# A change to a kernel

A Trainium2 kernel in Tile for eight cores. Each change is traced through the code before it is run; then its result is given, and at the end why.

## The inputs

From the reference program:

~~~python
D_MODEL = 1024
BATCH = 1
SEQ = 128
DEPTH = 2
DEC_BATCH = 1
DEC_SEQ = 256
PAST_LEN = 128
GRID_W = 64
N_ATTN_LAYERS = (DEPTH + 1) // 2
N_FOURIER_LAYERS = DEPTH // 2
HEAD_DIM = 64
ATTN_WIDTH = D_MODEL // 2
N_HEADS = ATTN_WIDTH // HEAD_DIM
N_KV_HEADS = N_HEADS // 4
KV_GROUPS = N_HEADS // N_KV_HEADS
KV_WIDTH = N_KV_HEADS * HEAD_DIM
WINDOW = 128
Q_BLOCK = 128
POOL_WINDOWS = (2, 4, 8, 16)
POOL_GROUPS = len(POOL_WINDOWS)
POOL_WIDTH = D_MODEL // 2
POOL_GROUP_DIM = POOL_WIDTH // POOL_GROUPS
MIX_IN_A = ATTN_WIDTH + 2 * KV_WIDTH + POOL_WIDTH
MIX_OUT_A = ATTN_WIDTH + POOL_WIDTH
FOURIER_GROUPS = 4
FOURIER_WIDTH = D_MODEL
FOURIER_GROUP_DIM = FOURIER_WIDTH // FOURIER_GROUPS
N_EXPERT_GROUPS = 4
EXPERTS_PER_GROUP = 4
N_EXPERTS = N_EXPERT_GROUPS * EXPERTS_PER_GROUP
TOP_K = 2
D_EXPERT = D_MODEL // 2
ROPE_THETA = 10000.0
EPS = 1e-6
NEG = -1e30
kernel_name = "hybrid_dit_window_pool_fourier_hmoe_step"
~~~

The reference program's inputs, by name, type and shape, before any split over the cores:

~~~text
x_prompt: bfloat16 [1, 128, 1024]
x_sample: bfloat16 [1, 256, 1024]
cache_k: bfloat16 [1, 1, 128, 2, 64]
cache_v: bfloat16 [1, 1, 128, 2, 64]
c: bfloat16 [1, 1024]
c_ctx: bfloat16 [1024]
ada_w: bfloat16 [2, 1024, 6144]
ada_b: bfloat16 [2, 6144]
norm_mix: bfloat16 [2, 1024]
norm_ffn: bfloat16 [2, 1024]
a_w_in: bfloat16 [1, 1024, 1280]
a_q_norm: bfloat16 [1, 64]
a_k_norm: bfloat16 [1, 64]
a_sink: bfloat16 [1, 8]
pool_w: bfloat16 [1, 4, 128, 128]
pool_scale: bfloat16 [1, 512]
a_w_out: bfloat16 [1, 1024, 1024]
f_w_in: bfloat16 [1, 1024, 1024]
f_w_out: bfloat16 [1, 1024, 1024]
router_g_w: bfloat16 [2, 1024, 4]
router_g_b: bfloat16 [2, 4]
router_e_w: bfloat16 [2, 1024, 16]
router_e_b: bfloat16 [2, 16]
moe_w1: bfloat16 [2, 16, 1024, 512]
moe_w3: bfloat16 [2, 16, 1024, 512]
moe_w2: bfloat16 [2, 16, 512, 1024]
~~~

## The kernel

This version passes the check below. Lines that stand in the diff are not repeated here, as marked.

~~~python
# ... lines 1 to 4 stand in the diff
from concourse.kernels.custom_comms import mesh
F32 = mybir.dt.float32
BF = mybir.dt.bfloat16
FH = mybir.dt.float16
ALU = mybir.AluOpType
ACT = mybir.ActivationFunctionType
AX = mybir.AxisListType
G8 = [list(range(8))]
EIGHT = ("core_a", "core_b", "hbm")
def input_shard_spec():
    return {
        "c": (None, EIGHT),
        "c_ctx": (EIGHT,),
        "ada_w": (None, EIGHT, None),
        "cache_k": (None, None, None, "core_a", None),
        "cache_v": (None, None, None, "core_a", None),
        "a_sink": (None, EIGHT),
        "pool_w": (None, ("core_a", "core_b"), None, "hbm"),
        "pool_scale": (None, EIGHT),
        "f_w_in": (None, None, ("core_a", "core_b")),
        "moe_w1": (None, EIGHT, None, None),
        "moe_w3": (None, EIGHT, None, None),
        "moe_w2": (None, EIGHT, None, None),
    }
def _constants():
# ... lines 30 to 44 stand in the diff
    rot = np.zeros((128, 128))
    for p in range(128):
        d = p % 64
        pos = (t // 64) if d < 32 else (t % 64)
        i = d % 32
        a = pos * fr[i % 16]
        cos[p], sin[p] = np.cos(a), np.sin(a)
        if i < 16:
            rot[p + 16, p] = -1.0
# ... lines 54 to 60 stand in the diff
            n = np.arange(T)
            lo = np.clip(n - w // 2, 0, T)
            hi = np.clip(n + w // 2, 0, T)
            m = ((n[None, :] >= lo[:, None]) & (n[None, :] < hi[:, None])) / (hi - lo)[:, None]
            return (m - np.eye(T)).T
        ms = mat(256).reshape(2, 128, 256).transpose(1, 0, 2).reshape(128, 512)
        pool.append(np.concatenate([mat(128), ms], 1))
    f["pool"] = np.stack(pool).astype(fh)
    n = np.arange(256)
    an = 2 * np.pi * (np.outer(n, n) % 256) / 256
    cc, sc = np.cos(an) / 16, np.sin(an) / 16
    ch = []
    for h in range(2):
        m = np.concatenate([cc[:, h * 128 : h * 128 + 128], sc[:, h * 128 : h * 128 + 128]], 1)
        ch.append(m.reshape(2, 128, 256).transpose(1, 0, 2).reshape(128, 512))
# ... lines 76 to 98 stand in the diff
        return sb.tile(shape, dt, name=name, tag=tag or name)
    def e_(name, shape, dt=F32, tag=None):
        return scratch[0].tile(shape, dt, name=name, tag=tag or name)
    def w_(name, shape, dt=F32):
        return wp.tile(shape, dt, name=name)
    def bank(shape, dt=F32):
# ... lines 105 to 233 stand in the diff
        P.tensor_copy(e[:, :, 0:16], src[:, :, 0:1].to_broadcast([128, 8, 16]))
        P.tensor_copy(e[:, :, 16:48], src[:, :, 1:2].to_broadcast([128, 8, 32]))
# ... lines 236 to 290 stand in the diff
    vu = e_("vu", [128, 3, 192], FH)
    for i in range(3):
        b = bank([128, 192])
        for k in range(8):
            mm(b[:], h0[:, k, i * 128 : i * 128 + 128], wvu[:, k, :], k == 0, k == 7)
# ... lines 296 to 302 stand in the diff
    mm(pb[:, 128:384], vu[:, 1, 64:192], poolm[:, 128:384], True, False)
    mm(pb[:, 128:384], vu[:, 2, 64:192], poolm[:, 384:640], False, True)
    pooled = e_("pooled", [128, 384], FH)
    S.copy(pooled[:], pb[:])
# ... lines 307 to 313 stand in the diff
        n = 128 if i == 0 else 384
        s = bank([128, n])
        if i == 0:
# ... lines 317 to 323 stand in the diff
        nm = w_("nm", [128, 1])
        V.tensor_scalar(nm[:], m[:], snk[:], -1.0, ALU.max, ALU.mult)
        pe = w_("pe", [128, 384], FH)
        den = w_("den", [128, 1])
        esk = w_("esk", [128, 1])
        S.activation(pe[:, 0:n], s[:], ACT.Exp, bias=nm[:], accum_out=den[:])
        S.activation(esk[:], snk[:], ACT.Exp, bias=nm[:])
# ... lines 331 to 337 stand in the diff
        (V.tensor_copy if i % 2 else S.copy)(pT[:, i, 0:n], b[:, 0:n])
        o = ob[0:64, i * 128 : i * 128 + 128]
        if i == 0:
            mm(o, vu[:, 0, 0:64], pT[:, 0, 0:128])
        else:
            mm(o, vu[:, 1, 0:64], pT[:, i, 0:128], True, False)
# ... lines 344 to 397 stand in the diff
            for r in range(8):
                mm(o[:, j, :], w[:, r, j * 128 : j * 128 + 128], src[:, r, :], r == 0, r == 7)
        return o
    def norm_mod(x, gs, sh, nm, f32=False):
        q = w_("nsq", [128, 8, 48], BF)
        S.activation(q[:], x[:], ACT.Square)
        a = w_("na", [128, 8, 48])
        P.tensor_tensor(a[:], x[:], gs[:], ALU.mult)
        b = bank([128, 48])
# ... lines 407 to 413 stand in the diff
        hf = None
        if f32:
            hf = t_("hf" + nm, [128, 8, 48])
            P.tensor_tensor(hf[:], a[:], sh[:], ALU.add)
        return h16, hf
    def route(l, hf):
        b = bank([48, 20])
        mm(b[:], one1[:], brf[l][:], True, False)
        for k in range(8):
            mm(b[:], hf[:, k, :], wrf[l][:, k, :], False, k == 7)
        L = w_("rL", [48, 20])
        V.tensor_copy(L[:], b[:])
        gm = w_("rgm", [48, 1])
        V.tensor_reduce(gm[:], L[:, 0:4], AX.X, ALU.max)
        ngm = w_("rngm", [48, 1])
        V.tensor_scalar(ngm[:], gm[:], -1.0, None, ALU.mult)
        eg = w_("reg", [48, 4])
        gsum = w_("rgs", [48, 1])
        S.activation(eg[:], L[:, 0:4], ACT.Exp, bias=ngm[:], accum_out=gsum[:])
        pen = w_("rpen", [48, 4])
        V.tensor_scalar(pen[:], L[:, 0:4], gm[:], -1.0, ALU.is_ge, ALU.add)
        lm = w_("rlm", [48, 4, 4])
        V.scalar_tensor_tensor(lm[:], pen[:].unsqueeze(2).to_broadcast([48, 4, 4]), 1e30, L[:, 4:20].rearrange("p (a b) -> p a b", a=4), ALU.mult, ALU.add)
        t8 = w_("rt8", [48, 8])
        lf = lm[:].rearrange("p a b -> p (a b)")
        V.max(t8[:], lf)
        nm1 = w_("rnm", [48, 1])
        V.tensor_scalar(nm1[:], t8[:, 0:1], -1.0, None, ALU.mult)
        e = w_("re", [48, 16])
        S.activation(e[:], lf, ACT.Exp, bias=nm1[:])
        es = w_("res", [48, 16])
        ssum = w_("rss", [48, 1])
        V.scalar_tensor_tensor(es[:], lf, t8[:, 1:2], e[:], ALU.is_ge, ALU.mult, accum_out=ssum[:])
        V.tensor_tensor(ssum[:], ssum[:], gsum[:], ALU.mult)
        V.reciprocal(ssum[:], ssum[:])
# ... lines 449 to 571 stand in the diff
~~~

## The check

Each version is built for the chip and then run in the instruction-level simulator with its race detector on. The run must end, and the outputs must be finite and agree with the reference within bounds. A version can fail by a data race, a semaphore race, a deadlock, NaN or inf, wrong values, a read of memory that it has not written, or a refusal by the build. The simulator fills memory that was never written with NaN and refuses most reads of bytes that still belong to an earlier tile. Tile gives a tile its slot at its first write; tiles of one tag take their slots in the order in which the code first writes them, while other ready work may be reordered; a deadlock over slots is found when the kernel is built.

## Change 1, to the kernel above

~~~diff
--- before.py
+++ after.py
@@ -1,4 +1,5 @@
 import numpy as np
+from contextlib import ExitStack
 import ml_dtypes
 import concourse.bass as bass
 from concourse import mybir
@@ -30,15 +31,13 @@
     f = {}
     bf, fh = ml_dtypes.bfloat16, np.float16
     eye = np.eye(128, dtype=np.float32)
-    f["idb"] = eye.astype(bf)
-    f["idh"] = eye.astype(fh)
     t = np.arange(256)
     band = np.where(np.abs(t[:, None] - t[None, :]) <= 128, 0.0, -1e30)
-    f["band"] = band.reshape(2, 128, 256).transpose(1, 0, 2).astype(bf)
-    blk = np.zeros((128, 128), np.float32)
-    blk[:64, :64] = 1
-    blk[64:, 64:] = 1
-    f["blk"] = blk.astype(bf)
+    band = band.reshape(2, 128, 256).transpose(1, 0, 2).reshape(128, 512)
+    blk2 = np.zeros((128, 2), np.float32)
+    blk2[:64, 0] = 1
+    blk2[64:, 1] = 1
+    f["kb"] = np.concatenate([eye, band, blk2], 1).astype(bf)
     fr = 10000.0 ** (-np.arange(16, dtype=np.float64) / 16)
     cos = np.zeros((128, 256))
     sin = np.zeros((128, 256))
@@ -54,7 +53,9 @@
         else:
             rot[p - 16, p] = 1.0
     f["rope"] = np.stack([cos, sin], 1).astype(np.float32)
-    f["rot"] = rot.astype(np.float32)
+    tri = (np.arange(128)[:, None] < np.arange(128)[None, :]).astype(np.float32)
+    iota = np.tile(1000.0 + np.arange(128), (128, 1))
+    f["kh"] = np.concatenate([eye, tri, iota, rot], 1).astype(fh)
     pool = []
     for w in (2, 4, 8, 16):
         def mat(T):
@@ -76,23 +77,28 @@
     f["chan"] = np.stack(ch).astype(fh)
     a1 = 2 * np.pi * (np.outer(n[:128], n[:128]) % 128) / 128
     r1 = 1 / np.sqrt(128.0)
-    pr = np.concatenate([np.cos(a1) * r1, -np.sin(a1) * r1], 1)
-    sm = np.stack([cc, -sc], 0).reshape(2, 2, 128, 256).transpose(2, 0, 1, 3).reshape(128, 1024)
-    f["dft"] = np.concatenate([pr, sm], 1).astype(fh)
+    tok = np.array([(0, 16 * r + t) if t < 16 else (1, 32 * r + t - 16) for r in range(8) for t in range(48)])
+    D = np.zeros((2, 384, 384))
+    for st, (cm, sm) in enumerate(((np.cos(a1) * r1, np.sin(a1) * r1), (cc, sc))):
+        ix = np.where(tok[:, 0] == st)[0]
+        D[0][np.ix_(ix, ix)] = cm[np.ix_(tok[ix, 1], tok[ix, 1])]
+        D[1][np.ix_(ix, ix)] = -sm[np.ix_(tok[ix, 1], tok[ix, 1])]
+    f["dft"] = D.reshape(2, 3, 128, 384).transpose(2, 1, 0, 3).reshape(128, 2304).astype(fh)
     return f
 def kernel(tc, ins, outs):
     nc = tc.nc
     C = {k: nc.inline_tensor(v, name="cst_" + k) for k, v in _constants().items()}
     pid = nc.sync.partition_id()
-    from contextlib import ExitStack
     with ExitStack() as st:
         sb = st.enter_context(tc.sbuf_pool(name="sb", bufs=1))
         wp = st.enter_context(tc.sbuf_pool(name="wp", bufs=2))
         ps = st.enter_context(tc.psum_pool(name="ps", bufs=8))
+        st.enter_context(tc.manual_schedule(engines={mybir.EngineType.SP}))
         _body(nc, tc, ins, outs, C, pid, sb, wp, ps, st)
 def _body(nc, tc, ins, outs, C, pid, sb, wp, ps, st):
     V, S, P, T = nc.vector, nc.scalar, nc.gpsimd, nc.tensor
     dma = nc.sync.dma_start
+    I32 = mybir.dt.int32
     early_cm = tc.sbuf_pool(name="early", bufs=1)
     scratch = [early_cm.__enter__()]
     def t_(name, shape, dt=F32, tag=None):
@@ -105,129 +111,137 @@
         return ps.tile(shape, dt, name="bk")
     def mm(out, lhsT, rhs, start=True, stop=True):
         T.matmul(out, lhsT, rhs, start=start, stop=stop)
-    def const(name, shape, dt, src=None, al=None):
-        x = (al or t_)(name, shape, dt)
-        s = C[name][:] if src is None else src
-        if len(shape) == 3 and len(s.shape) == 2:
-            s = s.rearrange("p (a b) -> p a b", a=shape[1])
-        dma(out=x[:], in_=s)
-        return x
-    eps = t_("eps", [128, 1])
-    V.memset(eps[:], 1e-6)
-    tl = t_("tl", [128, 1])
-    S.activation(tl[:], eps[:], ACT.Ln)
-    def rsq(out, in_, scale, p=128):
-        S.activation(out, in_, ACT.Ln, scale=scale, bias=eps[0:p, :])
-        S.activation(out, out, ACT.Exp, scale=-0.5)
+    queue = []
+    def bulk(out, in_):
+        i = dma(out=out, in_=in_).ins
+        if len(queue) >= 2:
+            tc.add_manual_dep(i, queue[-2].name, mybir.DependencyInfo(mybir.DependencyClass.Sync, mybir.DependencyReason.DATA), reason="pace")
+        queue.append(i)
+    def bcast(out, in_, **kw):
+        with tc.collective(replica_groups=G8, shared_outs=[out], sems=1) as cc:
+            (sem,) = cc.sems
+            cc.remote_dma_broadcast_einops(out, in_, remote_sem=sem, **kw)
+            cc.wait_inc(sem, 16, acquire=[out])
+    def rsq(out, in_, scale, shape):
+        m = w_("rq_m", shape)
+        y = out
+        u = w_("rq_u", shape)
+        V.tensor_scalar(m[:], in_, scale, 1e-6, ALU.mult, ALU.add)
+        V.tensor_scalar(y.bitcast(I32), m[:].bitcast(I32), 1, None, ALU.logical_shift_right)
+        V.tensor_scalar(y.bitcast(I32), y.bitcast(I32), -1, 0x5F3759DF, ALU.mult, ALU.add)
+        for _ in range(2):
+            V.tensor_tensor(u[:], y, y, ALU.mult)
+            V.scalar_tensor_tensor(u[:], u[:], -0.5, m[:], ALU.mult, ALU.mult)
+            V.scalar_tensor_tensor(y, u[:], 1.5, y, ALU.add, ALU.mult)
     cT = t_("cT", [128, 2], BF)
     dma(out=cT[:, 0:1], in_=ins["c_ctx"][:].rearrange("(p a) -> p a", a=1))
     dma(out=cT[:, 1:2], in_=ins["c"][0].rearrange("(p a) -> p a", a=1))
     ada = {}
-    def load_ada(l, i):
-        ada[l, i] = t_("ada%d%d" % (l, i), [128, 3072], BF, ("w1_10", "w3_10")[i])
-        if l == 0 and i == 0:
-            dma(out=ada[l, i][:, 0:2048], in_=ins["ada_w"][l, :, 0:2048])
-        else:
-            dma(out=ada[l, i][:], in_=ins["ada_w"][l, :, i * 3072 : i * 3072 + 3072])
-    load_ada(0, 0)
+    ada[0, 0] = t_("ada00", [128, 3072], BF, "w1_10")
+    ada[0, 1] = t_("ada01", [128, 3072], BF, "w3_10")
+    dma(out=ada[0, 0][:, 0:2048], in_=ins["ada_w"][0, :, 0:2048])
     xt = e_("xt", [128, 3, 1024], BF)
     dma(out=xt[:, 0, :], in_=ins["x_prompt"][0])
-    dma(out=xt[:, 1:3, :], in_=ins["x_sample"][0].rearrange("(a p) d -> p a d", p=128))
+    xs = ins["x_sample"][0].rearrange("(a p) d -> p a d", p=128)
+    dma(out=xt[:, 1, :], in_=xs[:, 0])
+    dma(out=xt[:, 2, :], in_=xs[:, 1])
+    kh = t_("kh", [128, 512], FH)
+    dma(out=kh[:], in_=C["kh"][:])
+    idh, tri, iota, rot = (kh[:, 128 * i : 128 * i + 128] for i in range(4))
     rows = e_("rows", [128, 128], BF)
     dma(out=rows[0:96, :], in_=ins["ada_b"].rearrange("l (c p) -> (l c) p", p=128))
     dma(out=rows[96:112, :], in_=ins["norm_mix"].rearrange("l (c p) -> (l c) p", p=128))
     dma(out=rows[112:128, :], in_=ins["norm_ffn"].rearrange("l (c p) -> (l c) p", p=128))
-    idb = const("idb", [128, 128], BF)
-    idh = const("idh", [128, 128], FH)
+    kb = t_("kb", [128, 642], BF)
+    dma(out=kb[:], in_=C["kb"][:])
+    idb, band, blk2 = kb[:, 0:128], kb[:, 128:640].rearrange("p (a b) -> p a b", a=2), kb[:, 640:642]
     win = ins["a_w_in"][0].rearrange("(k p) n -> p k n", p=128)
     wqk = e_("wqk", [128, 8, 128], BF)
     wvu = e_("wvu", [128, 8, 192], BF)
     wkv = e_("wkv", [128, 8, 256], BF)
-    dma(out=wqk[:, :, 0:64], in_=win[:, :, bass.ds(pid * 64, 64)])
-    dma(out=wqk[:, :, 64:128], in_=win[:, :, bass.ds((pid // 4) * 64 + 512, 64)])
-    dma(out=wvu[:, :, 0:64], in_=win[:, :, bass.ds((pid // 4) * 64 + 640, 64)])
-    dma(out=wvu[:, :, 64:192], in_=win[:, :, bass.ds((pid // 2) * 128 + 768, 128)])
+    bulk(wqk[:, :, 0:64], win[:, :, bass.ds(pid * 64, 64)])
+    bulk(wqk[:, :, 64:128], win[:, :, bass.ds((pid // 4) * 64 + 512, 64)])
+    bulk(wvu[:, :, 0:64], win[:, :, bass.ds((pid // 4) * 64 + 640, 64)])
+    bulk(wvu[:, :, 64:192], win[:, :, bass.ds((pid // 2) * 128 + 768, 128)])
+    xo = e_("xo", [48, 1024], BF)
+    dma(out=xo[0:16, :], in_=ins["x_prompt"][0, bass.ds(pid * 16, 16), :])
+    dma(out=xo[16:48, :], in_=ins["x_sample"][0, bass.ds(pid * 32, 32), :])
     gq = t_("gq", [128, 1], BF)
     dma(out=gq[0:64, :], in_=ins["a_q_norm"][0].rearrange("(p a) -> p a", a=1))
     dma(out=gq[64:128, :], in_=ins["a_k_norm"][0].rearrange("(p a) -> p a", a=1))
-    rope = const("rope", [128, 2, 256], F32, al=e_)
-    rot = const("rot", [128, 128], F32, al=e_)
-    blk = const("blk", [128, 128], BF, al=e_)
-    band = const("band", [128, 2, 256], BF, al=e_)
+    rope = e_("rope", [128, 2, 256])
+    dma(out=rope[:], in_=C["rope"][:])
     sink = t_("sink", [128, 1], BF)
     dma(out=sink[:], in_=ins["a_sink"][0:1, 0:1].to_broadcast([128, 1]))
     ckv = e_("ckv", [128, 2, 64], BF)
     dma(out=ckv[:, 0, :], in_=ins["cache_k"][0, 0, :, 0, :])
     dma(out=ckv[:, 1, :], in_=ins["cache_v"][0, 0, :, 0, :])
-    poolm = const("pool", [128, 640], FH, C["pool"][bass.ds(pid // 2, 1)].rearrange("a p n -> (a p) n"), al=e_)
+    poolm = e_("poolm", [128, 640], FH)
+    dma(out=poolm[:], in_=C["pool"][bass.ds(pid // 2, 1)].rearrange("a p n -> (a p) n"))
     pw = e_("pw", [128, 64], BF)
     dma(out=pw[:], in_=ins["pool_w"][0, 0])
     osc = t_("osc", [128, 1], BF)
     V.memset(osc[0:64, :], 1.0)
     dma(out=osc[64:128, :], in_=ins["pool_scale"][0].rearrange("(p a) -> p a", a=1))
-    dma(out=ada[0, 0][:, 2048:3072], in_=ins["ada_w"][0, :, 2048:3072])
-    load_ada(0, 1)
-    xo = e_("xo", [48, 1024], BF)
-    dma(out=xo[0:16, :], in_=ins["x_prompt"][0, bass.ds(pid * 16, 16), :])
-    dma(out=xo[16:48, :], in_=ins["x_sample"][0, bass.ds(pid * 32, 32), :])
+    bulk(ada[0, 0][:, 2048:3072], ins["ada_w"][0, :, 2048:3072])
+    for i in range(2):
+        bulk(ada[0, 1][:, 1536 * i : 1536 * i + 1536], ins["ada_w"][0, :, 3072 + 1536 * i : 4608 + 1536 * i])
+    bulk(wkv[:], win[:, :, 512:768])
+    kg = e_("kg", [128, 64], BF)
+    dma(out=kg[:], in_=ins["a_k_norm"][0:1, :].to_broadcast([128, 64]))
     wout = t_("wout", [128, 8, 1024], BF)
-    dma(out=wout[0:64], in_=ins["a_w_out"][0, 0:512].rearrange("(r p) n -> p r n", p=64))
-    dma(out=wout[64:128], in_=ins["a_w_out"][0, 512:1024].rearrange("(r p) n -> p r n", p=64))
+    for i in range(2):
+        for h in range(2):
+            bulk(wout[64 * i : 64 * i + 64, 4 * h : 4 * h + 4], ins["a_w_out"][0, 512 * i + 256 * h : 512 * i + 256 * h + 256].rearrange("(r p) n -> p r n", p=64))
     wr = [t_("wr%d" % l, [128, 8, 20], BF) for l in range(2)]
     br = [t_("br%d" % l, [1, 20], BF) for l in range(2)]
-    for l in range(2):
-        dma(out=wr[l][:, :, 0:4], in_=ins["router_g_w"][l].rearrange("(k p) n -> p k n", p=128))
-        dma(out=wr[l][:, :, 4:20], in_=ins["router_e_w"][l].rearrange("(k p) n -> p k n", p=128))
+    def load_router(l):
+        bulk(wr[l][:, :, 0:4], ins["router_g_w"][l].rearrange("(k p) n -> p k n", p=128))
+        bulk(wr[l][:, :, 4:20], ins["router_e_w"][l].rearrange("(k p) n -> p k n", p=128))
         dma(out=br[l][:, 0:4], in_=ins["router_g_b"][l : l + 1])
         dma(out=br[l][:, 4:20], in_=ins["router_e_b"][l : l + 1])
+    load_router(0)
     W1, W3, W2 = {}, {}, {}
-    def load_moe(l):
-        for e in range(2):
-            g = "%d%d" % ((0, 0) if (l, e) == (1, 1) else (l, e))
-            W1[l, e] = t_("w1_%d%d" % (l, e), [128, 8, 512], BF, "w1_" + g)
-            W3[l, e] = t_("w3_%d%d" % (l, e), [128, 8, 512], BF, "w3_" + g)
-            W2[l, e] = t_("w2_%d%d" % (l, e), [128, 4, 1024], BF, "w2_" + g)
-            for W, nm in ((W1, "moe_w1"), (W3, "moe_w3")):
-                for h in range(2):
-                    dma(out=W[l, e][:, 4 * h : 4 * h + 4, :], in_=ins[nm][l, e, 512 * h : 512 * h + 512].rearrange("(k p) n -> p k n", p=128))
+    def load_moe(l, e):
+        g = "%d%d" % ((0, 0) if (l, e) == (1, 1) else (l, e))
+        W1[l, e] = t_("w1_%d%d" % (l, e), [128, 8, 512], BF, "w1_" + g)
+        W3[l, e] = t_("w3_%d%d" % (l, e), [128, 8, 512], BF, "w3_" + g)
+        W2[l, e] = t_("w2_%d%d" % (l, e), [128, 4, 1024], BF, "w2_" + g)
+        for W, nm in ((W1, "moe_w1"), (W3, "moe_w3")):
             for h in range(2):
-                dma(out=W2[l, e][:, 2 * h : 2 * h + 2, :], in_=ins["moe_w2"][l, e, 256 * h : 256 * h + 256].rearrange("(k p) n -> p k n", p=128))
-    load_moe(0)
-    dma(out=wkv[:], in_=win[:, :, 512:768])
-    kg = e_("kg", [128, 64], BF)
-    dma(out=kg[:], in_=ins["a_k_norm"][0:1, :].to_broadcast([128, 64]))
+                bulk(W[l, e][:, 4 * h : 4 * h + 4, :], ins[nm][l, e, 512 * h : 512 * h + 512].rearrange("(k p) n -> p k n", p=128))
+        for h in range(2):
+            bulk(W2[l, e][:, 2 * h : 2 * h + 2, :], ins["moe_w2"][l, e, 256 * h : 256 * h + 256].rearrange("(k p) n -> p k n", p=128))
+    load_moe(0, 0)
+    load_moe(0, 1)
     sl = t_("sl", [128, 2])
-    sc = t_("sc", [128, 2, 2], FH)
-    S.activation(sl[:], cT[:], ACT.Exp, scale=-1.0)
-    V.tensor_scalar(sl[:], sl[:], 1.0, None, ALU.add)
-    V.reciprocal(sl[:], sl[:])
-    V.tensor_tensor(sl[:], sl[:], cT[:], ALU.mult)
-    V.tensor_copy(sc[:, 0, :], sl[:])
-    V.tensor_tensor(sc[:, 1, :], sl[:], sc[:, 0, :], ALU.subtract)
-    rps = bank([128, 128], BF)
-    T.transpose(rps[:], rows[:], idb[:])
+    th0 = t_("th0", [128, 2])
+    sc = t_("sc", [128, 4], FH)
+    S.activation(th0[:], cT[:], ACT.Tanh, scale=0.5)
+    V.tensor_scalar(sl[:], cT[:], 0.5, None, ALU.mult)
+    V.scalar_tensor_tensor(sl[:], th0[:], 1.0, sl[:], ALU.add, ALU.mult)
+    V.tensor_copy(sc[:, 0:2], sl[:])
+    V.tensor_tensor(sc[:, 2:4], sl[:], sc[:, 0:2], ALU.subtract)
+    M = [t_("M%d" % l, [128, 48, 2]) for l in range(2)]
     rowT = t_("rowT", [128, 128])
-    S.copy(rowT[:], rps[:])
-    M = [t_("M%d" % l, [128, 48, 2]) for l in range(2)]
     def mods(l, c0, n, tag):
-        a = bank([128, n, 2])
+        a = bank([128, n, 4])
         for i in range(n):
             q = (c0 + i) % 24
             w = ada[l, (c0 + i) // 24][:, q * 128 : q * 128 + 128]
-            mm(a[:, i, :], w, sc[:, 0, :], True, False)
-            mm(a[:, i, :], w, sc[:, 1, :], False, True)
-        snd = t_("ms" + tag, [128, n * 2])
+            mm(a[:, i, :], w, sc[:])
+        lo = t_("ml" + tag, [128, n, 2])
+        snd = t_("ms" + tag, [128, n, 2])
         rcv = t_("mr" + tag, [128, 8, n * 2])
-        V.tensor_copy(snd[:], a[:].rearrange("p n c -> p (n c)"))
-        mesh.tile_mesh_allgather_device(tc, rcv[:], snd[:], "R p f -> S p R f", replica_groups=G8)
+        S.copy(lo[:], a[:, :, 2:4])
+        V.tensor_tensor(snd[:], a[:, :, 0:2], lo[:], ALU.add)
+        bcast(rcv[:], snd[:].rearrange("p n c -> p (n c)"), repeat="R p f -> S p R f")
         m = M[l][:, c0 : c0 + n, :]
         V.tensor_reduce(m.rearrange("p n c -> p (n c)"), rcv[:].rearrange("p r f -> p f r"), AX.X, ALU.add)
         V.tensor_tensor(m, m, rowT[:, 48 * l + c0 : 48 * l + c0 + n].unsqueeze(2).to_broadcast([128, n, 2]), ALU.add)
-    def gs_of(l, v, row0, mul, nm):
+    def gs_of(l, v, row0, nm):
         g = t_(nm, [128, 8, 2])
         V.scalar_tensor_tensor(g[:], M[l][:, v * 8 : v * 8 + 8, :], 1.0, rowT[:, row0 : row0 + 8].unsqueeze(2).to_broadcast([128, 8, 2]), ALU.add, ALU.mult)
-        if mul != 1.0:
-            V.tensor_scalar(g[:], g[:], mul, None, ALU.mult)
         return g
     def expand(src, nm):
         e = t_(nm, [128, 8, 48])
@@ -236,55 +250,64 @@
         return e
     ssx = t_("ssx", [128, 3])
     junk = e_("junk", [128, 1024], BF, "h0")
+    junk2 = e_("junk2", [128, 1024], BF)
     rsx = t_("rsx", [128, 3])
     xn = e_("xn", [128, 3, 1024], FH)
     xnT = e_("xnT", [128, 8, 384], FH)
     for i in range(3):
-        S.activation(junk[:], xt[:, i, :], ACT.Square, accum_out=ssx[:, i : i + 1])
-        rsq(rsx[:, i : i + 1], ssx[:, i : i + 1], 1.0 / 1024)
+        if i == 1:
+            V.scalar_tensor_tensor(junk2[:], xt[:, i, :], 1.0, xt[:, i, :], ALU.mult, ALU.mult, accum_out=ssx[:, i : i + 1])
+        else:
+            S.activation(junk[:], xt[:, i, :], ACT.Square, accum_out=ssx[:, i : i + 1])
+    rsq(rsx[:], ssx[:], 1.0 / 1024, [128, 3])
+    for i in range(3):
         V.tensor_scalar(xn[:, i, :], xt[:, i, :], rsx[:, i : i + 1], None, ALU.mult)
+    mods(0, 0, 16, "a")
+    rps = bank([128, 128], BF)
+    T.transpose(rps[:], rows[:], idb)
+    S.copy(rowT[:], rps[:])
     for k in range(8):
         b = bank([128, 384], FH)
         for i in range(3):
-            T.transpose(b[:, i * 128 : i * 128 + 128], xn[:, i, k * 128 : k * 128 + 128], idh[:])
+            T.transpose(b[:, i * 128 : i * 128 + 128], xn[:, i, k * 128 : k * 128 + 128], idh)
         (S.copy if k % 2 else V.tensor_copy)(xnT[:, k, :], b[:])
-    xT = t_("xT", [128, 8, 48])
-    b = bank([128, 8, 48], BF)
-    for k in range(8):
-        T.transpose(b[:, k, :], xo[:, k * 128 : k * 128 + 128], idb[0:48, 0:48])
-    S.copy(xT[:], b[:])
-    mods(0, 0, 16, "a")
-    gs0 = gs_of(0, 1, 96, 1.0, "gs0")
+    gs0 = gs_of(0, 1, 96, "gs0")
     h0 = e_("h0", [128, 8, 384], FH)
     for k in range(8):
         V.tensor_scalar(h0[:, k, 0:128], xnT[:, k, 0:128], gs0[:, k, 0:1], M[0][:, k, 0:1], ALU.mult, ALU.add)
         V.tensor_scalar(h0[:, k, 128:384], xnT[:, k, 128:384], gs0[:, k, 1:2], M[0][:, k, 1:2], ALU.mult, ALU.add)
+    idf = t_("idf", [128, 128])
+    P.tensor_copy(idf[:], idh)
     gf = t_("gf", [128, 1])
-    V.tensor_scalar(gf[0:64, :], gq[0:64, :], 0.125, None, ALU.mult)
-    V.tensor_copy(gf[64:128, :], gq[64:128, :])
-    cosg = e_("cosg", [128, 256])
-    rotg = e_("rotg", [128, 128], FH)
-    V.tensor_scalar(cosg[:], rope[:, 0, :], gf[:], None, ALU.mult)
-    V.tensor_scalar(rotg[:], rot[:], gf[:], None, ALU.mult)
+    P.tensor_scalar(gf[0:64, :], gq[0:64, :], 0.125, None, ALU.mult)
+    P.tensor_copy(gf[64:128, :], gq[64:128, :])
     z = bank([128, 384])
     for k in range(8):
         mm(z[:], wqk[:, k, :], h0[:, k, :], k == 0, k == 7)
     sq = e_("sq", [128, 384], BF)
     S.activation(sq[:], z[:], ACT.Square)
-    ss = bank([128, 384])
-    mm(ss[:], blk[:], sq[:])
-    rz = e_("rz", [128, 384])
-    rsq(rz[:], ss[:], 1.0 / 64)
+    zg = e_("zg", [128, 384])
+    V.tensor_scalar(zg[:], z[:], gf[:], None, ALU.mult)
+    ss = bank([128, 3, 2])
+    for i in range(3):
+        mm(ss[:, i, :], sq[:, i * 128 : i * 128 + 128], blk2)
+    rz = e_("rz", [128, 3, 2])
+    rsq(rz[:], ss[:], 1.0 / 64, [128, 3, 2])
+    rzx = e_("rzx", [128, 3, 2, 64])
+    V.tensor_copy(rzx[:], rz[:].unsqueeze(3).to_broadcast([128, 3, 2, 64]))
+    rzb = bank([128, 384])
+    for i in range(3):
+        mm(rzb[:, i * 128 : i * 128 + 128], rzx[:, i].rearrange("p a b -> p (a b)"), idf[:])
     zn = e_("zn", [128, 384], FH)
-    V.tensor_tensor(zn[:], z[:], rz[:], ALU.mult)
+    V.tensor_tensor(zn[:], zg[:], rzb[:], ALU.mult)
     rp = bank([128, 256])
-    mm(rp[:], rotg[:], zn[:, 128:384])
+    mm(rp[:], rot, zn[:, 128:384])
     qkp = e_("qkp", [64, 2, 384], FH)
-    V.tensor_scalar(qkp[:, 0, 0:128], zn[0:64, 0:128], gf[0:64, :], None, ALU.mult)
-    V.tensor_scalar(qkp[:, 1, 0:128], zn[64:128, 0:128], gf[64:128, :], None, ALU.mult)
+    V.tensor_copy(qkp[:, 0, 0:128], zn[0:64, 0:128])
+    V.tensor_copy(qkp[:, 1, 0:128], zn[64:128, 0:128])
     t1 = e_("t1", [128, 256])
     t2 = e_("t2", [128, 256])
-    V.tensor_tensor(t1[:], zn[:, 128:384], cosg[:], ALU.mult)
+    P.tensor_tensor(t1[:], zn[:, 128:384], rope[:, 0, :], ALU.mult)
     V.tensor_tensor(t2[:], rp[:], rope[:, 1, :], ALU.mult)
     V.tensor_tensor(qkp[:, 0, 128:384], t1[0:64], t2[0:64], ALU.add)
     V.tensor_tensor(qkp[:, 1, 128:384], t1[64:128], t2[64:128], ALU.add)
@@ -296,7 +319,7 @@
         S.copy(vu[:, i, :], b[:])
     ckT = e_("ckT", [64, 128], BF)
     b = bank([64, 128], BF)
-    T.transpose(b[:], ckv[:, 0, :], idb[:])
+    T.transpose(b[:], ckv[:, 0, :], idb)
     S.copy(ckT[:], b[:])
     pb = bank([128, 384])
     mm(pb[:, 0:128], vu[:, 0, 64:192], poolm[:, 0:128])
@@ -307,7 +330,7 @@
     ob = bank([128, 384])
     mm(ob[64:128, :], pw[:], pooled[:])
     snk = t_("snk", [128, 1])
-    V.tensor_copy(snk[:], sink[:])
+    P.tensor_copy(snk[:], sink[:])
     pT = e_("pT", [128, 3, 384], FH)
     for i in range(3):
         q = qkp[:, 0, i * 128 : i * 128 + 128]
@@ -317,7 +340,7 @@
             mm(s[:], q, qkp[:, 1, 0:128])
         else:
             mm(s[:, 0:256], q, qkp[:, 1, 128:384], True, False)
-            mm(s[:, 0:256], idb[:], band[:, i - 1, :], False, True)
+            mm(s[:, 0:256], idb, band[:, i - 1, :], False, True)
             mm(s[:, 256:384], q, ckT[:])
         m = w_("m", [128, 1])
         V.tensor_reduce(m[:], s[:], AX.X, ALU.max)
@@ -331,7 +354,7 @@
         V.tensor_tensor(den[:], den[:], esk[:], ALU.add)
         V.reciprocal(den[:], den[:])
         dg = w_("dg", [128, 128], FH)
-        V.tensor_scalar(dg[:], idh[:], den[:], None, ALU.mult)
+        V.tensor_scalar(dg[:], idh, den[:], None, ALU.mult)
         b = bank([128, 384])
         for j in range(n // 128):
             mm(b[:, j * 128 : j * 128 + 128], pe[:, j * 128 : j * 128 + 128], dg[:])
@@ -344,54 +367,59 @@
             mm(o, vu[:, 2, 0:64], pT[:, i, 128:256], False, False)
             mm(o, ckv[:, 1, :], pT[:, i, 256:384], False, True)
     oscf = t_("oscf", [128, 1])
-    V.tensor_copy(oscf[:], osc[:])
+    P.tensor_copy(oscf[:], osc[:])
     osend = e_("osend", [128, 8, 48], FH)
     V.tensor_scalar(osend[:, :, 0:16], ob[:, 0:128].rearrange("p (s t) -> p s t", s=8), oscf[:], None, ALU.mult)
     V.tensor_scalar(osend[:, :, 16:48], ob[:, 128:384].rearrange("p (s t) -> p s t", s=8), oscf[:], None, ALU.mult)
     orecv = t_("orecv", [128, 8, 48], FH)
     mesh.tile_mesh_alltoall_device(tc, orecv[:], osend[:], replica_groups=G8)
     mods(0, 16, 32, "b")
+    xT = t_("xT", [128, 8, 48])
+    b = bank([128, 8, 48], BF)
+    for k in range(8):
+        T.transpose(b[:, k, :], xo[:, k * 128 : k * 128 + 128], idb[0:48, 0:48])
+    S.copy(xT[:], b[:])
     gate = [None, None]
     GS, SH, G5 = [None, None], [None, None], [None, None]
     def late_mods(l):
         gate[l] = expand(M[l][:, 16:24, :], "gate%d" % l)
-        GS[l] = expand(gs_of(l, 4, 112 + 8 * l, 1.0, "gsf%d" % l), "GS%d" % l)
+        GS[l] = expand(gs_of(l, 4, 112 + 8 * l, "gsf%d" % l), "GS%d" % l)
         SH[l] = expand(M[l][:, 24:32, :], "SH%d" % l)
         G5[l] = expand(M[l][:, 40:48, :], "G5%d" % l)
     late_mods(0)
     kvb = bank([128, 256])
     for k in range(8):
         mm(kvb[:], h0[:, k, 0:128], wkv[:, k, :], k == 0, k == 7)
-    ko = e_("ko", [128, 2, 64], BF)
-    vo = e_("vo", [128, 2, 64], BF)
+    ko = t_("ko", [128, 2, 64], BF)
+    vo = t_("vo", [128, 2, 64], BF)
     kss = t_("kss", [128, 2])
+    krs = t_("krs", [128, 2])
     kj = e_("kj", [128, 64])
     kn = e_("kn", [128, 2, 64])
     S.copy(vo[:].rearrange("p a b -> p (a b)"), kvb[:, 128:256])
     for a in range(2):
         S.activation(kj[:], kvb[:, 64 * a : 64 * a + 64], ACT.Square, accum_out=kss[:, a : a + 1])
-    rsq(kss[:], kss[:], 1.0 / 64)
+    rsq(krs[:], kss[:], 1.0 / 64, [128, 2])
     for a in range(2):
-        V.tensor_scalar(kn[:, a, :], kvb[:, 64 * a : 64 * a + 64], kss[:, a : a + 1], None, ALU.mult)
+        V.tensor_scalar(kn[:, a, :], kvb[:, 64 * a : 64 * a + 64], krs[:, a : a + 1], None, ALU.mult)
         V.tensor_tensor(ko[:, a, :], kn[:, a, :], kg[:], ALU.mult)
-    dma(out=outs[2][0, 0], in_=ko[:])
-    dma(out=outs[3][0, 0], in_=vo[:])
     early_cm.__exit__(None, None, None)
     scratch[0] = st.enter_context(tc.sbuf_pool(name="late", bufs=1, reuse_waits="tile"))
     ones = t_("ones", [128, 128], BF)
-    V.memset(ones[:], 1.0)
-    onesh = t_("onesh", [48, 128], FH)
-    V.memset(onesh[:], 1.0)
+    P.memset(ones[:], 1.0)
+    onesh = t_("onesh", [128, 128], FH)
+    P.memset(onesh[:], 1.0)
     one1 = t_("one1", [1, 48])
-    V.memset(one1[:], 1.0)
+    P.memset(one1[:], 1.0)
     wrf, brf = [], []
-    for l in range(2):
+    def router_prep(l):
         a = t_("wrf%d" % l, [128, 8, 20])
-        V.tensor_copy(a[:], wr[l][:])
+        P.tensor_copy(a[:], wr[l][:])
         c = t_("brf%d" % l, [1, 20])
-        V.tensor_copy(c[:], br[l][:])
+        P.tensor_copy(c[:], br[l][:])
         wrf.append(a)
         brf.append(c)
+    router_prep(0)
     def proj(src, w):
         o = bank([128, 8, 48])
         for j in range(8):
@@ -407,7 +435,7 @@
         for k in range(8):
             mm(b[:], ones[:], q[:, k, :], k == 0, k == 7)
         r = w_("nr", [128, 48])
-        rsq(r[:], b[:], 1.0 / 1024)
+        rsq(r[:], b[:], 1.0 / 1024, [128, 48])
         V.tensor_tensor(a[:], a[:], r[:].unsqueeze(1).to_broadcast([128, 8, 48]), ALU.mult)
         h16 = t_("h16" + nm, [128, 8, 48], FH)
         V.tensor_tensor(h16[:], a[:], sh[:], ALU.add)
@@ -449,123 +477,192 @@
         comb = w_("rcomb", [48, 16])
         V.tensor_scalar(comb[:], es[:], ssum[:], None, ALU.mult)
         return comb
-    def moe(l, h16, hf):
-        hall = e_("hall", [128, 8, 8, 48], FH)
-        mesh.tile_mesh_allgather_device(tc, hall[:].rearrange("p r k t -> p r (k t)"), h16[:].rearrange("p k t -> p (k t)"), "R p f -> S p R f", replica_groups=G8)
+    def moe(l, h16, hf, hook=None):
+        hn = e_("hn", [128, 3, 1024], FH)
+        hs = w_("hs", [48, 1024], FH)
+        b = bank([48, 1024], FH)
+        for k in range(8):
+            T.transpose(b[:, k * 128 : k * 128 + 128], h16[:, k, :], idh)
+        V.tensor_copy(hs[:, 0:512], b[:, 0:512])
+        S.copy(hs[:, 512:1024], b[:, 512:1024])
+        bcast(hn[:], hs[:], repeat="R (j p) f -> S (R p) j f", sizes={"p": 16})
         comb = route(l, hf)
-        D = w_("rD", [48, 16, 48], FH)
-        V.tensor_tensor(D[:], comb[:].unsqueeze(2).to_broadcast([48, 16, 48]), idh[0:48, 0:48].unsqueeze(1).to_broadcast([48, 16, 48]), ALU.mult)
-        cs = e_("rcs", [128, 8, 96], FH)
-        for hh in range(2):
-            b = bank([128, 384])
-            mm(b[:], onesh[:], D[:, 8 * hh : 8 * hh + 8, :].rearrange("p a b -> p (a b)"))
-            V.tensor_copy(cs[:, 4 * hh : 4 * hh + 4, :].rearrange("p a b -> p (a b)"), b[:])
-        cr = e_("rcr", [128, 8, 96], FH)
-        mesh.tile_mesh_alltoall_device(tc, cr[:], cs[:], replica_groups=G8)
-        acts = []
-        for e in range(2):
-            a = e_("act%d" % e, [128, 4, 384], FH)
-            acts.append(a)
-            cb = cr[:, :, 48 * e : 48 * e + 48]
-            for f in range(4):
-                p1 = bank([128, 8, 48])
-                p3 = bank([128, 8, 48])
-                for W, p in ((W1, p1), (W3, p3)):
-                    for k in range(8):
-                        mm(p[:], W[l, e][:, k, f * 128 : f * 128 + 128], hall[:, :, k, :], k == 0, k == 7)
-                th = w_("th", [128, 8, 48])
-                S.activation(th[:], p1[:], ACT.Exp, scale=-1.0)
-                u = w_("u", [128, 8, 48])
-                P.tensor_scalar(th[:], th[:], 1.0, None, ALU.add)
-                V.reciprocal(th[:], th[:])
-                V.tensor_tensor(u[:], p1[:], th[:], ALU.mult)
-                u2 = w_("u2", [128, 8, 48])
-                P.tensor_tensor(u2[:], u[:], cb, ALU.mult)
-                V.tensor_tensor(a[:, f, :].rearrange("p (r t) -> p r t", r=8), u2[:], p3[:], ALU.mult)
-        ys = e_("ys", [128, 8, 8, 48], FH)
-        yr = e_("yr", [128, 8, 8, 48], FH)
-        for j in range(8):
-            b = bank([128, 384])
+        cr = e_("cr", [128, 6])
+        bcast(cr[:].rearrange("p (j e) -> p j e", j=3), comb[:], rearrange="R (j p) (S e) -> S (R p) j e", sizes={"p": 16, "e": 2})
+        if hook:
+            hook()
+        mask = w_("mask", [128, 6], FH)
+        V.tensor_scalar(mask[:], cr[:], 0.0, None, ALU.is_gt)
+        ch = w_("ch", [128, 6])
+        P.tensor_scalar(ch[:], cr[:], 0.5, None, ALU.mult)
+        rk = bank([128, 8])
+        mm(rk[:, 0:6], tri, mask[:], True, False)
+        mm(rk[:, 2:6], onesh[:], mask[:, 0:4], False, False)
+        mm(rk[:, 4:6], onesh[:], mask[:, 0:2], False, True)
+        for j in range(3):
+            mm(rk[:, 6:8], onesh[:], mask[:, 2 * j : 2 * j + 2], j == 0, j == 2)
+        pos = w_("pos", [128, 6])
+        V.scalar_tensor_tensor(pos[:], mask[:], 1000.0, rk[:, 0:6], ALU.mult, ALU.add)
+        cnt = w_("cnt", [128, 1], I32)
+        V.tensor_reduce(cnt[:], rk[:, 6:8], AX.X, ALU.max)
+        G = e_("G", [128, 3, 2, 128], FH)
+        Gw = e_("Gw", [128, 3, 2, 128], FH)
+        GT = e_("GT", [128, 2, 384], FH)
+        hsel = e_("hsel", [128, 8, 256], FH)
+        acts = [e_("act%d" % e, [128, 4, 128], FH) for e in range(2)]
+        y = e_("y", [128, 2, 1024], FH)
+        ysb = e_("ys", [128, 2, 8, 4, 48], FH)
+        ys = [ysb[:, i] for i in range(2)]
+        yrb = e_("yr", [128, 2, 8, 4, 48], FH)
+        yr = [yrb[:, i] for i in range(2)]
+        def experts(rnd):
+            for j in range(3):
+                for e in range(2):
+                    c = 2 * j + e
+                    V.tensor_scalar(G[:, j, e, :], iota, pos[:, c : c + 1], None, ALU.is_equal)
+            for kk in range(4):
+                b = bank([128, 2, 256])
+                for k2 in range(2):
+                    k = 2 * kk + k2
+                    for j in range(3):
+                        mm(b[:, k2, :], hn[:, j, k * 128 : k * 128 + 128], G[:, j].rearrange("p a b -> p (a b)"), j == 0, j == 2)
+                (V.tensor_copy if kk % 2 else S.copy)(hsel[:, 2 * kk : 2 * kk + 2, :], b[:])
+            for j in range(3):
+                for e in range(2):
+                    c = 2 * j + e
+                    V.tensor_scalar(Gw[:, j, e, :], iota, pos[:, c : c + 1], ch[:, c : c + 1], ALU.is_equal, ALU.mult)
             for e in range(2):
+                p1 = [bank([128, 2, 128]) for _ in range(2)]
+                p3 = [bank([128, 2, 128]) for _ in range(2)]
                 for f in range(4):
-                    mm(b[:], W2[l, e][:, f, j * 128 : j * 128 + 128], acts[e][:, f, :], e + f == 0, e + f == 4)
-            (V.tensor_copy if j % 2 else S.copy)(ys[:, :, j, :], b[:].rearrange("p (r t) -> p r t", r=8))
-        mesh.tile_mesh_alltoall_device(tc, yr[:].rearrange("p r k t -> p r (k t)"), ys[:].rearrange("p r k t -> p r (k t)"), replica_groups=G8)
-        y = bank([128, 8, 48])
-        for r in range(8):
-            mm(y[:], idh[:], yr[:, r], r == 0, r == 7)
-        return y
+                    for W, p in ((W1, p1), (W3, p3)):
+                        for k in range(8):
+                            mm(p[f // 2][:, f % 2, :], W[l, e][:, k, f * 128 : f * 128 + 128], hsel[:, k, e * 128 : e * 128 + 128], k == 0, k == 7)
+                for h in range(2):
+                    th = w_("th", [128, 2, 128])
+                    S.activation(th[:], p1[h][:], ACT.Tanh, scale=0.5)
+                    u = w_("u", [128, 2, 128])
+                    V.scalar_tensor_tensor(u[:], th[:], 1.0, p1[h][:], ALU.add, ALU.mult)
+                    V.tensor_tensor(acts[e][:, 2 * h : 2 * h + 2, :], u[:], p3[h][:], ALU.mult)
+                b = bank([128, 3, 128], FH)
+                for j in range(3):
+                    T.transpose(b[:, j, :], Gw[:, j, e, :], idh)
+                S.copy(GT[:, e, :].rearrange("s (r j p) -> s r j p", r=8, j=3), b[:].rearrange("s j (r p) -> s r j p", r=8))
+            for e in range(2):
+                for h in range(2):
+                    b = bank([128, 512])
+                    for f in range(4):
+                        mm(b[:], acts[e][:, f, :], W2[l, e][:, f, 512 * h : 512 * h + 512], f == 0, f == 3)
+                    (V.tensor_copy if h else S.copy)(y[:, e, 512 * h : 512 * h + 512], b[:])
+            for k in range(8):
+                b = bank([128, 384])
+                for e in range(2):
+                    mm(b[:], y[:, e, k * 128 : k * 128 + 128], GT[:, e, :], e == 0, e == 1)
+                o = ys[k // 4][:, :, k % 4, :]
+                bb = b[:].rearrange("p (r t) -> p r t", r=8)
+                if rnd:
+                    V.tensor_tensor(o, bb, o, ALU.add)
+                else:
+                    (V.tensor_copy if k % 2 else S.copy)(o, bb)
+        n_max = nc.values_load(cnt[0:1, 0:1], min_val=0, max_val=384)
+        experts(0)
+        with tc.If(n_max > 128):
+            for rnd in (1, 2):
+                V.tensor_scalar(pos[:], pos[:], -128.0, None, ALU.add)
+                experts(rnd)
+        for i in range(2):
+            bcast(yr[i].rearrange("p r k t -> p r (k t)"), ys[i].rearrange("p r k t -> p r (k t)"), rearrange="R p S f -> S p R f")
+        out = []
+        for i in range(2):
+            o = bank([128, 4, 48])
+            for r in range(8):
+                mm(o[:], idh, yr[i][:, r], r == 0, r == 7)
+            out.append(o)
+        return out
     def resid(x, p, g, nm, dt=F32):
-        t = w_("rs", [128, 8, 48])
-        V.tensor_tensor(t[:], p[:], g[:], ALU.mult)
         o = t_("x" + nm, [128, 8, 48], dt)
-        V.tensor_tensor(o[:], t[:], x[:], ALU.add)
+        n = 8 // len(p)
+        for i, pp in enumerate(p):
+            t = w_("rs", [128, n, 48])
+            s = slice(n * i, n * i + n)
+            V.tensor_tensor(t[:], pp[:], g[:, s, :], ALU.mult)
+            V.tensor_tensor(o[:, s, :], t[:], x[:, s, :], ALU.add)
         return o
-    x1 = resid(xT, proj(orecv, wout), gate[0], "1")
+    x1 = resid(xT, [proj(orecv, wout)], gate[0], "1")
     h16, hf = norm_mod(x1, GS[0], SH[0], "a", True)
-    load_ada(1, 0)
-    load_ada(1, 1)
-    mods(1, 0, 48, "c")
-    late_mods(1)
-    GSm = expand(gs_of(1, 1, 104, 1.0, "gsm"), "GSm")
-    SHm = expand(M[1][:, 0:8, :], "SHm")
-    chan = const("chan", [128, 2, 256], FH, C["chan"][bass.ds(pid % 2, 1)].rearrange("a p n -> (a p) n"), al=e_)
-    dft = const("dft", [128, 1280], FH, al=e_)
+    for i in range(2):
+        ada[1, i] = t_("ada1%d" % i, [128, 3072], BF, ("w1_10", "w3_10")[i])
+        for h in range(2):
+            bulk(ada[1, i][:, 1536 * h : 1536 * h + 1536], ins["ada_w"][1, :, 3072 * i + 1536 * h : 3072 * i + 1536 * h + 1536])
+    chan = e_("chan", [128, 2, 256], FH)
+    dma(out=chan[:], in_=C["chan"][bass.ds(pid % 2, 1)].rearrange("a p (c n) -> (a p) c n", c=2))
+    dft = e_("dft", [128, 3, 2, 384], FH)
+    bulk(dft[:].rearrange("p a b n -> p (a b n)"), C["dft"][:])
     fwi = e_("fwi", [128, 8, 256], BF)
-    dma(out=fwi[:], in_=ins["f_w_in"][0].rearrange("(k p) n -> p k n", p=128))
-    fT = e_("fT", [128, 2, 1024], BF)
-    AB = e_("AB", [128, 8, 256], FH)
+    bulk(fwi[:], ins["f_w_in"][0].rearrange("(k p) n -> p k n", p=128))
+    load_router(1)
+    L1 = {}
+    def layer1_prep():
+        mods(1, 0, 48, "c")
+        late_mods(1)
+        L1["GS"] = expand(gs_of(1, 1, 104, "gsm"), "GSm")
+        L1["SH"] = expand(M[1][:, 0:8, :], "SHm")
+        router_prep(1)
+        fT = e_("fT", [128, 2, 1024], BF, "y")
+        AB = L1["AB"] = e_("AB", [128, 8, 256], FH)
+        for k in range(8):
+            b = bank([128, 2, 128], BF)
+            for c in range(2):
+                T.transpose(b[:, c, :], fwi[:, k, c * 128 : c * 128 + 128], idb)
+            V.tensor_copy(fT[:, :, k * 128 : k * 128 + 128], b[:])
+        for k in range(8):
+            b = bank([128, 256])
+            for c in range(2):
+                mm(b[:], fT[:, c, k * 128 : k * 128 + 128], chan[:, c, :], c == 0, c == 1)
+            S.copy(AB[:, k, :], b[:])
+    y = moe(0, h16, hf, layer1_prep)
+    load_moe(1, 0)
+    fwo = t_("fwo", [128, 8, 1024], BF, "wout")
+    for h in range(4):
+        bulk(fwo[:, 2 * h : 2 * h + 2], ins["f_w_out"][0, 256 * h : 256 * h + 256].rearrange("(r p) n -> p r n", p=128))
+    load_moe(1, 1)
+    AB = L1["AB"]
+    x2 = resid(x1, y, G5[0], "2")
+    h16, _ = norm_mod(x2, L1["GS"], L1["SH"], "b")
+    hm = e_("hn", [128, 8, 8, 48], FH)
+    bcast(hm[:].rearrange("p r k t -> p r (k t)"), h16[:].rearrange("p k t -> p (k t)"), repeat="R p f -> S p R f")
+    hc = e_("hc", [128, 8, 384], FH, "ys")
+    for k in range(4):
+        V.tensor_copy(hc[:, 2 * k : 2 * k + 2].rearrange("p k (r t) -> p k r t", r=8), hm[:, :, 2 * k : 2 * k + 2].rearrange("p r k t -> p k r t"))
+    PQ = e_("PQ", [128, 3, 256], FH)
+    pq = [bank([128, 256]) for _ in range(3)]
     for k in range(8):
-        b = bank([128, 2, 128], BF)
+        for i in range(3):
+            mm(pq[i][:], hc[:, k, i * 128 : i * 128 + 128], AB[:, k, :], k == 0, k == 7)
+    for i in range(3):
+        (V.tensor_copy if i % 2 else S.copy)(PQ[:, i, :], pq[i][:])
+    fb = bank([128, 384])
+    for i in range(3):
         for c in range(2):
-            T.transpose(b[:, c, :], fwi[:, k, c * 128 : c * 128 + 128], idb[:])
-        V.tensor_copy(fT[:, :, k * 128 : k * 128 + 128], b[:])
-    for k in range(8):
-        b = bank([128, 256])
-        for c in range(2):
-            mm(b[:], fT[:, c, k * 128 : k * 128 + 128], chan[:, c, :], c == 0, c == 1)
-        S.copy(AB[:, k, :], b[:])
-    y = moe(0, h16, hf)
-    load_moe(1)
-    fwo = t_("fwo", [128, 8, 1024], BF, "wout")
-    dma(out=fwo[:], in_=ins["f_w_out"][0].rearrange("(r p) n -> p r n", p=128))
-    x2 = resid(x1, y, G5[0], "2")
-    h16, _ = norm_mod(x2, GSm, SHm, "b")
-    hm = e_("hall", [128, 8, 8, 48], FH)
-    mesh.tile_mesh_allgather_device(tc, hm[:].rearrange("p r k t -> p r (k t)"), h16[:].rearrange("p k t -> p (k t)"), "R p f -> S p R f", replica_groups=G8)
-    hc = e_("hc", [128, 8, 384], FH)
-    for r in range(8):
-        e = V if r % 2 else P
-        e.tensor_copy(hc[:, :, r * 16 : r * 16 + 16], hm[:, r, :, 0:16])
-        e.tensor_copy(hc[:, :, 128 + r * 32 : 160 + r * 32], hm[:, r, :, 16:48])
-    PQ = e_("PQ", [128, 3, 256], FH)
-    for i in range(3):
-        b = bank([128, 256])
-        for k in range(8):
-            mm(b[:], hc[:, k, i * 128 : i * 128 + 128], AB[:, k, :], k == 0, k == 7)
-        (V.tensor_copy if i % 2 else S.copy)(PQ[:, i, :], b[:])
-    fb = bank([128, 384])
-    mm(fb[:, 0:128], PQ[:, 0, 0:128], dft[:, 0:128], True, False)
-    mm(fb[:, 0:128], PQ[:, 0, 128:256], dft[:, 128:256], False, True)
-    for n, (c, kt) in enumerate(((0, 0), (1, 0), (0, 1), (1, 1))):
-        o = 256 + c * 512 + kt * 256
-        mm(fb[:, 128:384], PQ[:, 1 + kt, c * 128 : c * 128 + 128], dft[:, o : o + 256], n == 0, n == 3)
+            mm(fb[:], PQ[:, i, c * 128 : c * 128 + 128], dft[:, i, c, :], i + c == 0, i + c == 3)
     fsend = e_("fsend", [128, 8, 48], FH)
-    V.tensor_copy(fsend[:, :, 0:16], fb[:, 0:128].rearrange("p (s t) -> p s t", s=8))
-    S.copy(fsend[:, :, 16:48], fb[:, 128:384].rearrange("p (s t) -> p s t", s=8))
+    V.tensor_copy(fsend[:].rearrange("p r t -> p (r t)"), fb[:])
     frecv = t_("frecv", [128, 8, 48], FH)
     mesh.tile_mesh_alltoall_device(tc, frecv[:], fsend[:], replica_groups=G8)
-    x3 = resid(x2, proj(frecv, fwo), gate[1], "3")
+    x3 = resid(x2, [proj(frecv, fwo)], gate[1], "3")
     h16, hf = norm_mod(x3, GS[1], SH[1], "c", True)
     y = moe(1, h16, hf)
+    dma(out=outs[2][0, 0], in_=ko[:])
+    dma(out=outs[3][0, 0], in_=vo[:])
     x4 = resid(x3, y, G5[1], "4", BF)
-    b = bank([48, 1024], BF)
-    for k in range(8):
-        T.transpose(b[:, k * 128 : k * 128 + 128], x4[:, k, :], idb[:])
     fin = e_("fin", [48, 1024], BF)
-    V.tensor_copy(fin[:, 0:512], b[:, 0:512])
-    S.copy(fin[:, 512:1024], b[:, 512:1024])
-    fall = t_("fall", [48, 8, 1024], BF, "wout")
-    mesh.tile_mesh_allgather_device(tc, fall[:], fin[:], "R p f -> S p R f", replica_groups=G8)
-    dma(out=outs[0][0].rearrange("(r t) d -> t r d", r=8), in_=fall[0:16])
-    dma(out=outs[1][0].rearrange("(r t) d -> t r d", r=8), in_=fall[16:48])
+    for h in range(2):
+        b = bank([48, 512], BF)
+        for k in range(4):
+            T.transpose(b[:, k * 128 : k * 128 + 128], x4[:, 4 * h + k, :], idb)
+        (S.copy if h else V.tensor_copy)(fin[:, 512 * h : 512 * h + 512], b[:])
+    fall = e_("fall", [128, 3, 1024], BF, "yr")
+    bcast(fall[:], fin[:], repeat="R (j p) f -> S (R p) j f", sizes={"p": 16})
+    dma(out=outs[0][0], in_=fall[:, 0])
+    for R in range(8):
+        dma(out=outs[1][0, 32 * R : 32 * R + 32].rearrange("(j p) d -> p j d", p=16), in_=fall[16 * R : 16 * R + 16, 1:3])
~~~

### Trace

1. Hunks, in order.
   - Imports: `ExitStack` moves to the top.
   - Constants: `kb` packs eye, band and `blk2` (128+512+2 = 642 columns). `kh` packs eye, tri, iota and rot (512 columns). `dft` becomes 3·2·384 = 2304 columns.
   - SP goes under manual schedule. `bulk` paces DMAs, `bcast` is a new collective wrapper, and `rsq` becomes integer/Newton work on VectorE.
   - `ada` loads are inlined and the router and MoE loads are split. `sc` becomes [128,4].
   - `rowT` is declared ahead of `mods`, and its transpose moves. `mods` takes one matmul per chunk.
   - Attention prologue: `rsx` is computed in one call, `zg`, `rzx` and `rzb` are new, and gains move to GpSimd.
   - `xT` moves later, and `ko`/`vo` move to pool `sb`.
   - `moe` is rewritten with token selection, a `tc.If`, a hook and split outputs.
   - Layer 1 setup goes into `layer1_prep`. Tags `hn`, `ys`, `yr`, `y` and `wout` are shared.
   - Fourier and final output layouts change.

2. Constants. Do the slices match the packing? `kb[:, 0:128]`, `kb[:, 128:640]` with a=2, and `kb[:, 640:642]` give eye, [128,2,256] band and `blk2`. The four 128-wide slices of `kh` unpack to `idh, tri, iota, rot` in concatenation order. Both DMAs stand before the first uses. fp16 holds 1000..1127 exactly.

3. `rsq`. Each instruction has at most one PSUM input: `V.tensor_scalar(m[:], in_, ...)` brings PSUM data to SBUF first. The -1·y + magic step runs through fp32 and loses some low bits. Two Newton steps follow, (u+1.5)·y with u = -0.5·m·y², taking a seed error of about 3% to roughly 5e-6. `y.bitcast(I32)` is written before it is read. This part gives the right numbers.

4. `mods`, first call. `a = bank([128, n, 4])` with n=16 is 256 bytes per partition. For i=0, q=0 and the weight slice is `ada[0,0]` columns 0:128; for i=8, 1024:1152; for i=15, 1920:2048. All lie inside the first load, 0:2048. `sc` columns 0:2 hold the high parts and 2:4 the residues. `S.copy(lo[:], a[:, :, 2:4])` followed by an add with one PSUM input is legal. `rcv` is [128,8,32].

5. The last line of `mods` reads another tile: `V.tensor_tensor(m, m, rowT[:, 48 * l + c0 : 48 * l + c0 + n]...`. For l=0, c0=0, n=16 that is `rowT[:, 0:16]`. Who writes those bytes, and when? The old text ran `T.transpose(rps[:], rows[:], idb[:])` and `S.copy(rowT[:], rps[:])` above the definition of `mods`. The new text keeps only `rowT = t_("rowT", [128, 128])` there, which allocates and writes nothing.

6. In the new order, after the `xn` loop, stand `mods(0, 0, 16, "a")`, then `rps = bank([128, 128], BF)`, `T.transpose(rps[:], rows[:], idb)` and `S.copy(rowT[:], rps[:])`. Nothing between the declaration and the call writes `rowT`: the intervening lines define functions, compute `ssx` and `rsx`, and write `xn`. `mods` is called immediately and not deferred, so its add is recorded before the only write of `rowT`.

7. Could scheduling rescue it? Dependencies follow the recorded access order. With the read recorded first, the later `S.copy` is a write after a read and must come after the add. The tile gets its slot only at its first write, so the read has no written bytes behind it under any schedule. A reordering that put the copy first would violate the recorded order. The consumers `gs_of` and `h0` would take `M[0]` from this add. This is a read of never-written data at `rowT[:, 0:16]`, met early in the kernel.

8. Of the later reads of `rowT`, `gs0` reads columns 96:104 after the copy, and `mods(0, 16, 32, "b")` reads 16:48 after it. `mods(1, 0, 48, "c")` reads 48:96. Only the first call is affected.

9. Attention norm. `ss[:, i, a]` sums squares over each 64-row half. `rzx` repeats each result 64 times, and the matmul with `idf` transposes it, so `rzb[m, n]` carries the half of m for token n. `zn` takes `zg` from SBUF and `rzb` from PSUM. GpSimd's new operands (`idh`, `gq`, `zn`, `rope`, `osc`, `sink`) are all SBUF, so the rule that GpSimd cannot touch PSUM is kept.

10. Rank counting. The `tri` matmul starts columns 0:6. Columns 2:6 and 4:6 accumulate with start false, then 6:8 begins with start true. The Trainium skill's PSUM page says `first_mm` clears bits over the whole bank but not data; the 0:6 group is finished in issue order by then, so its values stand. Selected positions are 1000+rank and unselected ones at most 383, so `is_equal` with iota cannot match an unselected token. Rounds 1 and 2 shift by 128, covering ranks up to 383.

11. Experts. The `hsel` bank is 2·256·4 = 2048 bytes, exactly one bank, and its two groups run one after the other. p1/p3 groups finish k=0..7 before the next start in the same bank: f=0 writes `p1[0]` half 0, f=1 half 1, f=3 `p1[1]` half 1. First-write order is p1[0], p3[0], p1[1], p3[1], which needs four of eight slots. The missing 0.5 of the tanh form sits in `ch`, hence in `Gw` and `GT`. Token order r, j, p in `GT` matches t = 16j+p in `ys`.

12. Tags. `fT` under `y` is last read by the `AB` matmuls, before `y` is first written. `hc` and `ysb` are both 3072 fp16 elements, as are `fall` and `yrb` in size. `ada[1,*]` takes `w1_10`/`w3_10` after `mods` "b", and `load_moe(1, 0)` follows the hook's `mods` "c". `load_moe(1, 1)` takes the `00` tags after `moe(0)`. No cycle shows in this SP order. The internals of the collective calls are not printed, so nothing is claimed about them.

13. Fourier. `dft` rows follow the (r, t) token order, matching `hc` rearranged as `p k (r t)`, and the six matmuls into `fb` start only at i+c=0. The output slices of `fall` place 16 partitions per rank.

14. Weighing: everything traced closes except `rowT`. Its first reader precedes its only writer in program order, on every schedule. If such a read were let through, NaN would be expected in `M[0]`, but the check on unwritten memory should be met first. The forecast is a read of memory never written.

Verdict before the run: it reads memory that it has not written, or goes out of bounds (chance of passing: 4 in 100).

### Result

The version read memory that it had not written, or went out of bounds.

~~~text
concourse.bass_interp.WorkerFailure: Worker process crashed during simulation: 1 (exit code 1), 6 (exit code 1), 8 (exit code 1)
Worker 1 raised RuntimeError: Attempt to read data for sbuf tensor rowT_202 (id: 41) accessed memory that's uninitialized
(The other workers' errors are in this exception's `raised`, and on stderr.)
~~~

## Trying a fix

Steps 5 to 7 found it: worker 1's message names `rowT_202` (id 41), the tile that `mods(0, 0, 16, "a")` reads as `rowT[:, 0:16]`. A repair can put the transpose and `S.copy(rowT[:], rps[:])` ahead of that call; `mods` keeps its bias add.

~~~diff
--- before.py
+++ after.py
@@ -263,8 +263,8 @@
     for i in range(3):
         V.tensor_scalar(xn[:, i, :], xt[:, i, :], rsx[:, i : i + 1], None, ALU.mult)
-    mods(0, 0, 16, "a")
     rps = bank([128, 128], BF)
     T.transpose(rps[:], rows[:], idb)
     S.copy(rowT[:], rps[:])
+    mods(0, 0, 16, "a")
     for k in range(8):
         b = bank([128, 384], FH)
~~~

`S.copy` now writes all 128 columns of `rowT` before any of the three calls of `mods` or any `gs_of` reads them, and its inputs `rows` and `kb` are loaded earlier. No tile or bank is added; only the first-write order of two PSUM tiles changes. The main risk is a second fault that the early stop hid, in the rewritten `moe`, its `tc.If` or the collectives. Chance of passing: 77 in 100.

The patched version passed the check.

The run confirms the cause and that no second fault stops the simulated check; the patched version was not run on a chip. The patch cures the fault. It puts the transpose, which needs `rows` and `kb`, ahead of `mods(0, 0, 16, "a")`, so it gives up that part of the new order. The text shows no other `rowT` read ahead of its write.

## Why change 1 failed

Tile takes dependencies from the recorded order, so a read recorded ahead of a tile's only write has nothing to wait for, and no schedule may move that write before it. Until the change, the transpose and copy stood above `def mods`, which put them ahead of every call.

A chip would be harmed too (not run): the add would put whatever SBUF held into `M[0]` in place of the `ada_b` rows.

The trace in hindsight. The forecast was right, and steps 5 to 7 hold and decided it.

Step 12's "No cycle shows in this SP order" left the collectives' inside open. The patched version, which differs only in the order of these lines, passed, so in the simulator no deadlock stopped it and its outputs met the bounds.

To carry over. When a change moves a tile's only writing instruction below a helper's definition, check that the first call of that helper still comes after the write; declaring the tile early writes nothing.
